# A change to a kernel

A Trainium2 kernel in raw Bass. Each change is traced through the code before it is run; then its result is given, and at the end why.

## The inputs

From the reference program:

~~~python
D_MODEL = 1024
BATCH = 1
SEQ = 512
DEPTH = 1
HEAD_DIM = 64
NSA_HEADS = 8
NSA_KV_HEADS = 2
NSA_REP = NSA_HEADS // NSA_KV_HEADS
CMP_LEN = 32
CMP_STRIDE = 16
CMP_HIDDEN = 256
SLC_LEN = 64
SLC_COUNT = 16
WINDOW = 512
DSA_HEADS = 8
KV_LATENT = 128
IDX_HEADS = 8
IDX_DIM = 64
IDX_TOPK_MAX = 256
N_HEADS_TOTAL = NSA_HEADS + DSA_HEADS
MIX_WIDTH = N_HEADS_TOTAL * HEAD_DIM
N_BUCKETS = 32
BUCKET_EXACT = 16
BUCKET_MAX_DIST = 128
N_EXPERTS = 32
TOP_K = 4
D_EXPERT = D_MODEL
SWIGLU_LIMIT = 7.0
SWIGLU_ALPHA = 1.702
MOE_BLOCK = 128
Q_BLOCK = 128
SLC_Q_BLOCK = 32
FORCE_SCORE = 1e4
LN_EPS = 1e-5
RMS_EPS = 1e-6
DEEPNORM_ALPHA = (2 * DEPTH) ** 0.25
DEEPNORM_BETA = (8 * DEPTH) ** -0.25
IN_COLS = sum(IN_SPLITS)
kernel_name = 'hybrid_nsa_dsa_moe_deepnorm_block'
~~~

The reference program's inputs, by name, type and shape:

~~~text
x: float32 [1, 512, 1024]
c: float32 [1, 1024]
w_ada: float32 [1, 1024, 6144]
b_ada: float32 [1, 6144]
w_in: float32 [1, 1024, 2528]
cmp_k_pos: float32 [1, 32, 64]
cmp_k_w1: float32 [1, 2048, 256]
cmp_k_w2: float32 [1, 256, 64]
cmp_v_pos: float32 [1, 32, 64]
cmp_v_w1: float32 [1, 2048, 256]
cmp_v_w2: float32 [1, 256, 64]
ckv_gain: float32 [1, 128]
kidx_gain: float32 [1, 64]
kidx_bias: float32 [1, 64]
w_uk: float32 [1, 8, 128, 64]
w_uv: float32 [1, 8, 128, 64]
nsa_out_gain: float32 [1, 512]
dsa_out_gain: float32 [1, 512]
rel_bias: float32 [32, 16]
w_out: float32 [1, 1024, 1024]
ln1_gain: float32 [1, 1024]
ln1_bias: float32 [1, 1024]
w_router: float32 [1, 1024, 32]
b_router: float32 [1, 32]
w_gate: float32 [1, 32, 1024, 1024]
b_gate: float32 [1, 32, 1024]
w_up: float32 [1, 32, 1024, 1024]
b_up: float32 [1, 32, 1024]
w_down: float32 [1, 32, 1024, 1024]
b_down: float32 [1, 32, 1024]
ln2_gain: float32 [1, 1024]
ln2_bias: float32 [1, 1024]
~~~

## The kernel

This version passes the check below. Parts that the changes do not touch are left out, as marked.

~~~python
import math
from contextlib import ExitStack
import concourse.bass as bass
import numpy as np
from concourse import mybir
T = 512
D = 1024
P = 128
QT = T // P
KC = D // P
DH = 64
NH = 8
NG = 2
CMP_LEN, CMP_STRIDE = 32, 16
NCMP = (T - CMP_LEN) // CMP_STRIDE + 1
LC = CMP_LEN * DH // P
FH = 256
TOPK_KEYS = min(256, T // 4)
NE = 32
TOPK_EXP = 4
BIG = 1e30
ALPHA = 2 ** 0.25
N_BUCKETS = 32
EW = 1024
MW = 896
IN_COLS = 2528
W_IN_MOVES = [(896, 2048, 128), (1152, 2176, 152), (1816, 2328, 128), (2456, 2456, 72), (1944, 1536, 512)]
# ... lines 28 to 30 left out
QN, KCC, VCC, KSC, KWC, QD, QI, NAT = 0, 512, 640, 768, 896, 1024, 1536, 2048
NATW = 480
N_VS, N_VW, N_GATE, N_CKV, N_KI, N_WI = 0, 128, 256, 280, 408, 472
SLC, WIN, DSA = 0, 1, 2
STEPS = [(b, p, q) for p in range(4) for q in range(QT) for b in (SLC, WIN)]
STEPS += [(DSA, p, q) for p in range(4, NH) for q in range(QT)]
NS = len(STEPS)
CP = 32
NKK = 56
GT = 32
NX = 128
NXL = NX + 4
NOWHERE = 4096
C_ID, C_TRI, C_IOTA, C_CMASK, C_CAUS, C_TV, C_W = 0, 128, 256, 384, 512, 640, 644
M_J, M_IOTA, M_TIE, M_THR, M_K, M_PAR, M_E, M_W = 0, 1, 33, 66, 82, 210, 338, 339
FIRST_A, FIRST_B = 0, 1
def build_layer(nc, a, out):
    f32, bf16, i32, u32 = mybir.dt.float32, mybir.dt.bfloat16, mybir.dt.int32, mybir.dt.uint32
    ALU, ACT, AX = mybir.AluOpType, mybir.ActivationFunctionType, mybir.AxisListType
    ds = bass.ds
    ctx = ExitStack()
    with ctx:
        def sb(name, shape, dt=f32):
            return ctx.enter_context(nc.sbuf_tensor(name, shape, dt))
        def sem(name):
            return ctx.enter_context(nc.semaphore(name))
        arena = sb("arena", [P, 48, D])
        ring = arena[:, 0:24, :]
        att = arena[:, 24:40, :].rearrange("p a b -> p (a b)")
        hT = arena[:, 40:44, :].rearrange("p a (c t) -> p (a c) t", t=T)
        pa = arena[:, 44:48, :].rearrange("p a b -> p (a b)")
        ringf = ring[:, :, :].rearrange("p a b -> p (a b)")
        hTf = hT[:, :, :].rearrange("p a b -> p (a b)")
        w_in = ringf[:, 0:KC * IN_COLS].rearrange("p (k n) -> p k n", k=KC)
        ada1 = att[:, :].rearrange("p (k n) -> p k n", k=KC)
        def part(first, *shape):
            n = 1
            for s in shape:
                n *= s
            v = att[:, first:first + n]
            if len(shape) == 2:
                v = v.rearrange("p (a b) -> p a b", a=shape[0])
            return v
# ... lines 74 to 84 left out
        ada_rows1 = hTf[:, 0:512]
        mixT = hT
        xn = pa[:, :].rearrange("p (q n) -> p q n", q=QT)
        Sb = pa[:, :].rearrange("p (u h n) -> p u h n", u=4, h=2)
        rel = pa[:, 0:2048].rearrange("p (u h n) -> p u h n", u=2, h=2)
        X = pa[:, 2048:4096].rearrange("p (s g t) -> p s g t", s=2, g=NG)
        PT = ringf[:, 16384:19456].rearrange("p (u h n) -> p u h n", u=3, h=2)
# ... lines 92 to 101 left out
        cst = sb("cst", [P, C_W])
        ident = cst[:, C_ID:C_ID + P]
        identb = sb("identb", [P, P], bf16)
        master = sb("master", [P, 4, T])
# ... lines 106 to 111 left out
        cT, siluc = small[:, 0:8], small[:, 8:16]
        badaT, adaT = small[:, 16:32], small[:, 32:48]
        ckvg, kig, kib = small[:, 48:49], small[:, 49:50], small[:, 50:51]
        og = small[:, 52:60]
# ... lines 116 to 127 left out
        w2 = ringf[:, 20224:20480].rearrange("p (s f d) -> p s f d", s=2, f=2)
        wukv = ringf[:, 20480:21504].rearrange("p (s h d) -> p s h d", s=2, h=NH)
        sel_s = ringf[:, 21504:23040].rearrange("p (q t) -> p q t", q=3)
        E_sb = ringf[0:16, 21504:21504 + EW]
        selm = ringf[:, 23040:23808].bitcast(bf16).rearrange("p (q t) -> p q t", q=3)
        ada_bias = ringf[:, 20480:21504].rearrange("p (u n) -> p u n", u=4)
        rst, msq, rtmp = small[:, 580:584], small[:, 584:588], small[:, 588:592]
        ones = ringf[:, 24096:24224]
        cone = ringf[:, 24320:24576].bitcast(bf16)
        banks = ctx.enter_context(nc.psum_tensor("banks", [P, 8, 512], f32))
        bank = [banks[:, n, :] for n in range(8)]
        YB = [(bank[m], bank[n]) for m, n in ((7, 0), (1, 2), (3, 4), (1, 2))]
        XB = [bank[n] for n in (2, 3, 4, 5, 6, 0, 1, 2)]
        e_d = nc.dram_tensor("bias_by_distance", (16, EW), f32).ap()
        w_out = ringf[:, 8192:16384].rearrange("p (k n) -> p k n", k=KC)
        ada_ring = [ringf[:, n * 4096:(n + 1) * 4096].rearrange("p (k n) -> p k n", k=KC) for n in range(4)]
        ada_half = ada_ring + ada_ring
        rows = [att[:, n * D:(n + 1) * D] for n in (0, 1, 2, 3, 6)]
        g1r, sc2r, sh2r, ln1g, ln1b = rows[0:5]
        ln2g, ln2b = arena[:, 24, :], arena[:, 25, :]
        x1 = xn
        yt = ringf[:, 16384:18432].rearrange("p (u n) -> p u n", u=2)
        h2 = ringf[:, 18432:20480].rearrange("p (u n) -> p u n", u=2)
        h2T = ringf[:, 20480:21504].rearrange("p (k t) -> p k t", k=KC)
        ada_part = ringf[:, 22016:22784].rearrange("p (u n) -> p u n", u=3)
# ... lines 153 to 156 left out
        TG = cb[:, 0:198].bitcast(bf16).rearrange("p (q e n) -> p q e n", q=QT, n=3)
# ... lines 158 to 185 left out
        WP = ringf[0:NE, 23328:23408].bitcast(bf16)
# ... lines 187 to 196 left out
        OH = ms[:, 1792:2048].bitcast(bf16).rearrange("p (q n) -> p q n", q=QT)
        def GU(b, k, m):
            return arena[:, 24 * b + 2 * k + m, :]
        def DN(b, q, c):
            return arena[:, 24 * b + 16 + 2 * q + c, :]
        acc = ringf[:, 0:4096].rearrange("p (q n) -> p q n", q=QT)
        ft = ringf[:, 4096:8192].rearrange("p (q n) -> p q n", q=QT)
        ada_d = nc.dram_tensor("conditioning", (3, D), f32).ap()
        h2_d = nc.dram_tensor("moe_input", (4 * T, D // 4), f32).ap()
        acc_d = nc.dram_tensor("moe_output", (4 * T, D // 4), f32).ap()
        h2_rows = h2_d.rearrange("(t j) n -> t (j n)", j=4)
        acc_rows = acc_d.rearrange("(t j) n -> t (j n)", j=4)
        bias_d = nc.dram_tensor("expert_bias", (4 * NE, 768), f32).ap()
        bias_rows_d = bias_d.rearrange("(e j) n -> e j n", j=4)
        loads = {}
        def loaded(name):
            if name not in loads:
                loads[name] = sem("ld_" + name)
            return loads[name]
        chain_s = {k: sem("own_" + k) for k in ("dve", "act", "pool")}
        s_bias = sem("bias_table_ready")
        s_bias_sb = sem("bias_table_in_sbuf")
        s_silu = sem("silu_ready")
        s_xT = sem("xT_ready")
        s_ada = sem("ada_ready")
        s_adaT = sem("ada_columns_ready")
        s_hT = sem("hT_ready")
# ... lines 224 to 257 left out
        s_cT, s_cTev = sem("cmp_T"), sem("cmp_T_in_sbuf")
        s_hTa, s_gsig, s_tab, s_idb = sem("hT_ready_act"), sem("gates_ready"), sem("table_row_ready"), sem("square_bf16_ready")
        s_quart, s_qev = sem("ada_quarters_done"), sem("ada_quarters_in_sbuf")
        s_y, s_yrd = sem("w_out_done"), sem("y_used")
# ... lines 262 to 287 left out
        NPJ = len(proj)
        def w_in_part(col):
            return 0 if col >= NAT else 1 if col >= QI else 4 if col >= QD else 2 if col >= KCC else 3
        def last_step(p):
            return 8 * p + 7 if p < 4 else 4 * p + 19
        def bias_rows(p):
            return (p, p + 4) if p < 4 else (2 * p, 2 * p + 1)
        def half_of(h):
            return slice(h * DH, (h + 1) * DH)
        def index_bank(n):
            return 4 if n % 2 == (n >= 8) else 6
        def pj_scale(i):
            return -0.125 if (i >= 12) else None
        def pj_wait(eng, i):
            if i < 8:
                eng.wait_ge(s_pev[i % 2], i // 2 + 1)
            else:
                eng.wait_ge(s_pev[1], i - 3)
# ... lines 306 to 308 left out
        def _(sp):
            def load(name, dst, src):
                sp.dma_start(dst, src).then_inc(loaded(name), 16)
            def row_load(n, src):
                dst = rows[n] if n < 5 else arena[:, 19 + n, :]
                load("rows", dst, src.to_broadcast([P, D]))
            def ada_load(n):
                c0 = (2, 2, 4, 4, 3, 3, 5, 5)[n] * D + (n % 2) * 512
                load(f"ada{n // 2}", ada_half[n], a["w_ada"][0, :, c0:c0 + 512].rearrange("(k p) n -> p k n", p=P))
            load("cst", cst[:, :], a["k_cst"])
            load("tab", onehot, a["k_onehot"])
            load("tab", tab[0:N_BUCKETS, :], a["rel_bias"])
            with nc.allow_non_contiguous_dma(reason="small vectors with features on partitions"):
                load("bada", cT, a["c"].rearrange("b (k p) -> p (b k)", p=P))
                load("bada", badaT, a["b_ada"][:, 0:2 * D].rearrange("b (k p) -> p (b k)", p=P))
            load("x", xn, a["x"].rearrange("b (q p) n -> p (b q) n", p=P))
            for part2 in range(4):
                load(f"ada{part2}", ada1[:, 2 * part2:2 * part2 + 2, :],
                     a["w_ada"][0, part2 * 256:(part2 + 1) * 256, 0:2 * D].rearrange("(k p) n -> p k n", p=P))
            for src, dst, w in W_IN_MOVES:
                load(f"w_in{w_in_part(dst)}", w_in[:, :, dst:dst + w],
                     a["w_in"][0, :, src:src + w].rearrange("(k p) n -> p k n", p=P))
            with nc.allow_non_contiguous_dma(reason="small vectors with features on partitions"):
                for s, n in enumerate(("cmp_k_pos", "cmp_v_pos")):
                    load("small", pos2[:, s, :], a[n][0].rearrange("(l p2) d -> (p2 d) l", p2=2))
                load("small", ckvg, a["ckv_gain"].rearrange("a p -> p a"))
                for half in range(2):
                    hs = slice(half * DH, (half + 1) * DH)
                    load("small", kig[hs], a["kidx_gain"].rearrange("a p -> p a"))
                    load("small", kib[hs], a["kidx_bias"].rearrange("a p -> p a"))
                for g in range(NG):
                    load("small", og[half_of(g), 0:4], a["nsa_out_gain"][:, 256 * g:256 * g + 256].rearrange("a (j d) -> d (a j)", d=DH))
                load("small", og[:, 4:8], a["dsa_out_gain"].rearrange("a (k p) -> p (a k)", p=P))
            for s, n in enumerate(("w_uk", "w_uv")):
                load("small", wukv[:, s], a[n][0].rearrange("h c d -> c h d"))
            for s, n in enumerate(("cmp_k_w2", "cmp_v_w2")):
                load("small", w2[:, s], a[n][0].rearrange("(f p) d -> p f d", p=P))
            sp.wait_ge(s_bias_sb, 1)
            load("tab", e_d, E_sb[:, :])
            sp.wait_ge(loaded("tab"), 48)
            sp.wait_ge(s_cbsb, 1)
            def masters(p):
                for half in range(2):
                    skewed = bass.AP(tensor=e_d.tensor, offset=bias_rows(p)[half] * EW + MW - T, ap=[[1, P], [1, T]])
                    load(f"master{p % 2}", master[:, 2 * (p % 2) + half, :], skewed)
            def masters_after(p):
                sp.wait_ge(s_ttr, 2 * last_step(p) + 2)
                masters(p + 2)
# ... lines 357 to 362 left out
            pj_wait(sp, 9)
            for s, src in enumerate((kcT, vcT)):
                for g in range(NG):
                    for lp in range(2):
                        sp.dma_start(X[lp * DH:(lp + 1) * DH, s, g, 0:T - 1],
                                     src[g * DH:(g + 1) * DH, lp:T - 1 + lp]).then_inc(s_X, 16)
            sp.wait_ge(s_proj, 12)
            for m in range(2):
# ... lines 371 to 373 left out
            for n in range(4):
                ada_load(n)
            for n, c in enumerate((2, 4, 3, 5)):
                for j in range(4):
                    c0 = c * D + 256 * j
# ... lines 379 to 391 left out
            def row_of(first, n):
                return first + n if type(first) is int else ds(first + n, 1)
            def gate_up_load(k, e, first, m):
                dst = arena[:, row_of(first, 2 * k + m), :]
                if type(first) is not int:
                    dst = dst.rearrange("p a n -> p (a n)")
                src = a["w_up" if m else "w_gate"][0, e].rearrange("a (p k) n -> k p (a n)", k=KC)[k]
                sp.dma_start(dst, src).then_inc(s_wg[k], 16)
            def down_load(q, e, first):
                rows2 = slice(first + 16 + 2 * q, first + 18 + 2 * q) if type(first) is int else ds(first + (16 + 2 * q), 2)
                src = a["w_down"][0, e].rearrange("a (p q c) n -> q p (a c) n", q=4, c=2)[q]
                sp.dma_start(arena[:, rows2, :], src).then_inc(s_wd[q], 16)
            def bias_load(sem_, c0, c1, e, b):
                dst = brow[1:P:GT, b, c0:c1]
                if type(b) is not int:
                    dst = dst.rearrange("p a n -> p (a n)")
                sp.dma_start(dst, bias_rows_d[e, :, c0:c1].rearrange("a j n -> (a j) n")).then_inc(sem_, 16)
            eA, eB = slice(FIRST_A, FIRST_A + 1), slice(FIRST_B, FIRST_B + 1)
            sp.wait_ge(s_quart, 4)
# ... lines 411 to 435 left out
            def second(k):
                if k < 4:
                    sp.wait_ge(s_wg[k], 32)
                for m in range(2):
                    gate_up_load(k, eB, 24, m)
            for k in (2, 4, 5, 6, 7):
                second(k)
            def rows_out(q):
                sp.wait_ge(s_h2, q + 1)
                sp.dma_start(h2_rows[q * P:(q + 1) * P, :], h2[:, q % 2, :]).then_inc(s_h2st[q % 2], 16)
                sp.wait_ge(s_x1, q + 1)
                sp.dma_start(acc_rows[q * P:(q + 1) * P, :], x1[:, q, :]).then_inc(s_zst, 16)
# ... lines 448 to 519 left out
        def _(pool):
            pool.wait_ge(loaded("cst"), 16)
            nc.gpsimd.memset(cone, 1.0)
            nc.gpsimd.memset(ones, 1.0)
            nc.gpsimd.tensor_copy(identb[:, :], ident).then_inc(s_idb, 1)
            pool.wait_ge(s_X, 16 * 8)
            pool.wait_ge(loaded("small"), 16 * 14)
# ... lines 527 to 537 left out
            def link(ins):
                own[0] += 1
                ins.then_inc(chain_s["pool"], 1)
                pool.wait_ge(chain_s["pool"], own[0])
# ... lines 542 to 576 left out
            def gather(ready, free):
                pool.wait_ge(s_idx, ready)
                if free is not None:
                    pool.wait_ge(s_xe, free)
                pool.sem_inc(s_past, 1)
                pool.indirect_dma_start(xg, None, h2_d, bass.IndirectOffsetOnAxis(ap=idx_g, axis=0),
                                        bounds_check=4 * T - 1, oob_is_err=False).then_inc(s_g, 16)
            def nowhere(before):
                if before:
                    pool.wait_ge(s_sc, 16 * before)
                pool.indirect_dma_start(acc_d, bass.IndirectOffsetOnAxis(ap=idx_s, axis=0), yb, None,
                                        bounds_check=4 * T - 1, oob_is_err=False, compute_op=ALU.add).then_inc(s_sc, 16)
            def scatter(moved, weighted, landed):
                pool.wait_ge(s_ix, moved)
                pool.wait_ge(s_yb, weighted)
                pool.wait_ge(s_sc, landed)
                pool.sem_inc(s_past, 1)
                pool.indirect_dma_start(acc_d, bass.IndirectOffsetOnAxis(ap=idx_s, axis=0), yb, None,
                                        bounds_check=4 * T - 1, oob_is_err=False, compute_op=ALU.add).then_inc(s_sc, 16)
# ... lines 596 to 612 left out
            pool.sem_inc(s_past, 1)
        @block.tensor
        def _(pe):
            pe.wait_ge(loaded("tab"), 32)
            pe.wait_ge(s_tab, 1)
            for n in range(2):
                nc.tensor.matmul(bank[n][0:16, :], tab[0:33, :], onehot[:, n * 512:(n + 1) * 512],
                                 start=True, stop=True).then_inc(s_bias, 1)
            for n in range(17):
                last = nc.tensor.matmul(bank[7][:, n * NH:(n + 1) * NH], onehot[:, 384 + 16 * n:384 + 16 * n + P], tab[0:33, 0:NH],
                                        start=True, stop=True)
            last.then_inc(s_cb, 1)
            pe.wait_ge(loaded("x"), 16)
            pe.wait_ge(loaded("cst"), 16)
            def x_transposes(k):
                for q in range(QT):
                    last = nc.tensor.transpose(XB[k][:, q * P:(q + 1) * P],
                                               xn[:, q, k * P:(k + 1) * P], ident)
                last.then_inc(s_xT, 1)
            for k in range(5):
                x_transposes(k)
            pe.wait_ge(s_bias_sb, 1)
            for k in range(5, 7):
                x_transposes(k)
            pe.wait_ge(s_silu, 2)
            pe.wait_ge(s_cbsb, 1)
            for k in range(KC):
                if k % 2 == 0:
                    pe.wait_ge(loaded(f"ada{k // 2}"), 16)
                for c in range(4):
                    last = nc.tensor.matmul(bank[7][32 * c:32 * c + 32, :], siluc[:, k:k + 1].to_broadcast([P, 32]),
                                            ada1[:, k, c * 512:(c + 1) * 512], start=(k == 0), stop=(k == KC - 1))
            last.then_inc(s_quart, 1)
            pe.wait_ge(s_qev, 1)
            for j in range(4):
                last = nc.tensor.transpose(bank[7][:, j * P:(j + 1) * P], ada_rows1[:, j * P:(j + 1) * P], ident)
            last.then_inc(s_ada, 1)
            pe.wait_ge(s_hT, 1)
            x_transposes(7)
            pe.wait_ge(s_hT, 4)
            pe.wait_ge(s_hTa, 4)
            def index_pair(n):
                q, hp = n // 4 + 1, n % 4
                for hh in range(2):
                    last = nc.tensor.matmul(bank[index_bank(n) + hh][:, 0:(q + 1) * P], qiT[half_of(hh), hp, q * P:(q + 1) * P],
                                            kiT[half_of(hh), 0:(q + 1) * P], start=True, stop=True)
                last.then_inc(s_is, 1)
            def after_projection(i):
                if i == 6:
                    pe.wait_ge(s_nat, 1)
                    for q in range(QT):
                        nc.tensor.transpose(bank[4][:, q * P:(q + 1) * P], nat[:, q, N_CKV:N_CKV + P], ident)
                        last = nc.tensor.transpose(bank[5][:, q * P:(q + 1) * P], kin[:, q, :], ident)
                    last.then_inc(s_ctr, 1)
                if i == 8:
# ... lines 668 to 702 left out
                if i == 18:
                    pe.wait_ge(s_gel, 1)
                    pe.wait_ge(s_kvev, 5)
                    for f in range(2):
                        last = nc.tensor.transpose(bank[4][:, f * P:(f + 1) * P], gelu[:, f * P:(f + 1) * P], ident)
                    last.then_inc(s_gT, 1)
                if i == 19:
                    pe.wait_ge(s_gTev, 1)
                    pe.wait_ge(s_kvev, 8)
                    pe.wait_ge(loaded("small"), 16 * 14)
                    for g in range(NG):
                        for f in range(2):
                            nc.tensor.matmul(bank[5][half_of(g), 0:CP], w2[:, 0, f, :], geluT[:, f, CP * g:CP * g + CP],
                                             start=(f == 0), stop=(f == 1))
                        for j in range(4):
                            for f in range(2):
                                last = nc.tensor.matmul(bank[4][CP * j:CP * j + CP, g * DH:(g + 1) * DH],
                                                        geluT[:, f, 2 * CP + CP * g:2 * CP + CP * g + CP], w2[:, 1, f, :],
                                                        start=(f == 0), stop=(f == 1))
                    last.then_inc(s_cmp, 1)
            for i, (tr, where, _dst) in enumerate(proj):
                if i in (0, 4, 8, 12, 16):
                    pe.wait_ge(loaded(f"w_in{i // 4}"), 16 * sum(w_in_part(m[1]) == i // 4 for m in W_IN_MOVES))
                if i >= 4:
                    pj_wait(pe, i - 4)
                b = bank[i % 4]
                for k in range(KC):
                    if not tr:
                        last = nc.tensor.matmul(b[:, 0:NATW], hT[:, k, where * P:(where + 1) * P],
                                                w_in[:, k, NAT:NAT + NATW], start=(k == 0), stop=(k == KC - 1))
                        continue
                    last = nc.tensor.matmul(b[:, :], w_in[:, k, where:where + P], hT[:, k, :], start=(k == 0), stop=(k == KC - 1))
                last.then_inc(s_proj, 1)
                after_projection(i)
# ... lines 737 to 745 left out
            def quarters_part(i, m):
                if m == 0:
                    pe.wait_ge(loaded(f"ada{i}"), 48)
                    pe.wait_ge(s_qev, i + 1)
                for k in (2 * m, 2 * m + 1):
                    for j in range(4):
                        last = nc.tensor.matmul(bank[7][32 * j:32 * j + 32, 0:256], siluc[:, k:k + 1].to_broadcast([P, 32]),
                                                ada_half[2 * i + j // 2][:, k, (j % 2) * 256:(j % 2 + 1) * 256],
                                                start=(k == 0), stop=(k == KC - 1))
                if m == 3:
                    last.then_inc(s_quart, 1)
# ... lines 757 to 770 left out
            def roots_spread(n):
                pe.wait_ge(s_rt, n + 1)
                for q in range(QT):
                    last = nc.tensor.matmul(bank[4 if n else 7][:, q * P:(q + 1) * P], rst[:, q:q + 1].to_broadcast([P, P]), ident,
                                            start=True, stop=True)
                last.then_inc(s_rb, 1)
            def mixed(q, n, k0, k1):
                for k in range(k0, k1):
                    pe.wait_ge(s_mix, k + 1 if k >= 4 else 4)
                    last = nc.tensor.matmul(YB[q][n][:, :], mixT[:, k, q * P:(q + 1) * P], w_out[:, k, n * 512:(n + 1) * 512],
                                            start=(k == 0), stop=(k == KC - 1))
                if k1 == KC:
                    last.then_inc(s_y, 1)
            def beside(s):
                if s in (6, 8):
                    g = (s - 6) // 2
                    pe.wait_ge(s_cN, g + 1)
                    for q in range(QT):
                        last = nc.tensor.transpose(bank[7 - g][:, q * P:(q + 1) * P], Pc[g][:, q * P:(q + 1) * P], ident)
                    last.then_inc(s_cT, 1)
                if s == 38:
# ... lines 792 to 821 left out
            def transposes(s):
                q = STEPS[s][2]
                pe.wait_ge(s_nrm, 2 * s + 2)
                if s:
                    pe.wait_ge(s_Tev, s)
                for half in range(2):
                    for kb in range(q + 1):
                        last = nc.tensor.transpose(bank[3 + half][:, kb * P:(kb + 1) * P], Sb[:, s % 4, half, kb * P:(kb + 1) * P], ident)
                last.then_inc(s_T, 1)
# ... lines 831 to 917 left out
            def slots():
                for q in range(QT):
                    last = nc.tensor.matmul(bank[4][:, 0:6], OH[:, q, :], TGk[:, q, :], start=(q == 0), stop=(q == QT - 1))
                last.then_inc(s_rtm, 1)
# ... lines 922 to 929 left out
            def strip(j):
                return slice(GT * j, GT * j + GT)
            def quarter(j):
                return slice(256 * j, 256 * j + 256)
            def two(v):
                return v.rearrange("p (m n) -> p m n", m=2)
            def gate_up(b, k, landed):
                pe.wait_ge(s_wg[k], landed)
                for j in range(4):
                    last = nc.tensor.matmul(two(bank[2 * b][strip(j), :]), hTe[:, k, :],
                                            arena[:, 24 * b + 2 * k:24 * b + 2 * k + 2, quarter(j)],
                                            start=False, stop=(k == KC - 1), skip_group_check=True)
                last.then_inc(s_a if k == KC - 1 else s_gu, 1)
            def down(b, q, landed):
                pe.wait_ge(s_wd[q], landed)
                for c in range(2):
                    for j in range(4):
                        last = nc.tensor.matmul(bank[2 * b + 1][strip(j), 0:256], actT[:, q, c, :], DN(b, q, c)[:, quarter(j)],
                                                start=False, stop=(q == 3 and c == 1), skip_group_check=True)
                last.then_inc(s_c if q == 3 else s_dn, 1)
            def down_begins(b, landed, ready):
                pe.wait_ge(s_at, ready)
                pe.wait_ge(s_db, ready)
                for q in (0, 1):
                    down(b, q, landed)
# ... lines 955 to 964 left out
            def land(m):
                return pe.value_load(land_i[0:1, ds(m, 1)], min_val=0, max_val=NE - 1)
            def next_slots(m):
                pe.wait_ge(s_oh, m + 3)
                pe.wait_ge(s_idx, m + 2)
                slots()
            def gate_up_begins(b, m, at):
                pe.wait_ge(s_gb, m + 1)
                pe.wait_ge(s_xe, m + 1)
                for k in range(6):
                    gate_up(b, k, at * 32 + 32)
            def second_half(b, m, at, at1):
                down_begins(1 - b, at1 * 16 + 16, m)
                for k in (6, 7):
                    gate_up(b, k, at * 32 + 32)
            def rest_of_down(b, at):
                for q in (2, 3):
                    down(b, q, at * 16 + 16)
# ... lines 983 to 1005 left out
            for q in (2, 3):
                down(0, q, 16 * NE)
            down_begins(1, 16 * NE, n_items)
            for q in (2, 3):
                down(1, q, 16 * NE)
        @block.scalar
        def _(act):
            act.wait_ge(loaded("bada"), 32)
            nc.scalar.activation(siluc, cT, ACT.Sigmoid).then_inc(s_silu, 1)
            act.wait_ge(s_quart, 1)
            nc.scalar.activation(ada_rows1, bank[7][:, :], ACT.Copy).then_inc(s_qev, 1)
            act.wait_ge(s_adaT, 2)
            for k in (1, 3, 5, 7):
                act.wait_ge(s_xT, k + 1)
                nc.scalar.activation(hT[:, k, :], XB[k][:, :], ACT.Identity, bias=adaT[:, k:k + 1],
                                     scale=adaT[:, 8 + k:9 + k]).then_inc(s_hTa, 1)
            def projected(i):
                act.wait_ge(s_proj, i + 1)
                dst = proj[i][2]
                src = bank[i % 4][:, 0:dst.shape[-1]]
                sc = pj_scale(i)
                nc.scalar.activation(dst, src, ACT.Copy, scale=1.0 if sc is None else sc).then_inc(s_pev[1], 1)
            def relu_pair(n):
                w = (n // 4 + 2) * P
                act.wait_ge(s_is, n + 1)
                if n >= 2:
                    act.wait_ge(s_isc, 2 * n - 2)
                nc.scalar.activation(rel[:, n % 2, :, 0:w], banks[:, index_bank(n):index_bank(n) + 2, 0:w], ACT.Relu).then_inc(s_relu, 1)
            def after_projection(i):
# ... lines 1035 to 1041 left out
                if i == 7:
                    act.wait_ge(s_ctr, 1)
                    act.wait_ge(loaded("small"), 16 * 14)
                    nc.scalar.activation(ckvT, bank[4][:, :], ACT.Copy, scale=ckvg).then_inc(s_cev, 1)
                    nc.scalar.activation(kiT, bank[5][:, :], ACT.Identity, scale=kig, bias=kib).then_inc(s_cev, 1)
                if i in (8, 9, 10, 11):
                    relu_pair(2 * i - 16)
# ... lines 1049 to 1055 left out
                if i == 15:
                    relu_pair(9)
                    act.wait_ge(s_ga, 1)
                    nc.scalar.activation(gt1, gt1, ACT.Tanh, scale=math.sqrt(2 / math.pi)).then_inc(s_gt, 1)
                    relu_pair(10)
                if i == 16:
# ... lines 1062 to 1073 left out
            def pair_out(p):
                if p < 4:
                    act.wait_ge(s_O, p + 1)
                else:
                    act.wait_ge(s_PV, last_step(p) + 1)
                nc.scalar.activation(mixT[:, p, :], bank[5 + p % 2][:, :], ACT.Copy).then_inc(s_oev, 1)
            def beside(s):
                if s in (2, 4):
                    g = (s - 2) // 2
                    act.wait_ge(s_cSub, g + 1)
                    nc.scalar.activation(Pc[g], Pc[g], ACT.Exp, scale=-1.0).then_inc(s_cExp, 1)
                if s in (7, 9):
                    g = (s - 7) // 2
                    act.wait_ge(s_cT, g + 1)
                    nc.scalar.activation(PcT[g], bank[7 - g][:, :], ACT.Copy).then_inc(s_cTev, 1)
                for p in range(NH - 1):
                    if s == last_step(p) + 4:
                        pair_out(p)
            for s in range(NS + 2):
                if s < NS:
                    n = (STEPS[s][2] + 1) * P
                    for u in (2 * s, 2 * s + 1):
                        act.wait_ge(s_ttr, u + 1)
                        nc.scalar.activation(Sb[:, s % 4, u % 2, 0:n], Sb[:, s % 4, u % 2, 0:n], ACT.Exp, scale=-1.0, bias=umin[:, u:u + 1],
                                             accum_out=usum[:, u:u + 1]).then_inc(s_exp, 1)
                beside(s)
# ... lines 1100 to 1106 left out
            def h2T_evac(q):
                act.wait_ge(s_rT, q + 1)
                if q:
                    act.wait_ge(s_rl, q)
                for n in range(2):
                    nc.scalar.activation(h2T[:, 4 * n:4 * n + 4, :], bank[5 + n][:, :].rearrange("p (k t) -> p k t", k=4), ACT.Copy).then_inc(s_rTev, 1)
# ... lines 1113 to 1118 left out
            for q in range(QT):
                if q == QT - 1:
                    h2T_evac(3)
                act.wait_ge(s_rnm, q + 1)
                nc.scalar.activation(ex4[:, q, :], lg[:, q, :], ACT.Exp, bias=rsm[:, 0, q:q + 1]).then_inc(s_rex, 1)
            def sigmoid(read, free):
                act.wait_ge(s_gdr, read)
                act.wait_ge(s_pr, free)
                nc.scalar.activation(sig, gcl, ACT.Sigmoid, scale=1.702).then_inc(s_sig, 1)
            act.wait_ge(s_tables, 1)
            n_items = act.value_load(ends_i[0:1, 0:1], min_val=NE, max_val=NX)
# ... lines 1130 to 1137 left out
            def link(ins):
                own[0] += 1
                ins.then_inc(chain_s["act"], 1)
                act.wait_ge(chain_s["act"], own[0])
            def root(q, scale):
                nc.scalar.activation(lnr[:, 0, q:q + 1], lnr[:, 0, q:q + 1], ACT.Sqrt, scale=scale).then_inc(s_lr, 1)
            for q in range(1, QT):
                act.wait_ge(s_al[q], 16)
                link(nc.scalar.activation(ft[:, q, :], acc[:, q, :], ACT.Copy, accum_out=lnst[:, q, 0:1]))
                link(nc.scalar.activation(lnmv[:, q, 0:1], lnst[:, q, 0:1], ACT.Copy, scale=-1.0 / D))
                if q == 1:
                    act.wait_ge(s_lv, QT + 1)
                    root(0, 1.0)
                link(nc.scalar.activation(ft[:, q, :], acc[:, q, :], ACT.Square, bias=lnmv[:, q, 0:1], accum_out=lnst[:, q, 1:2]))
                link(nc.scalar.activation(lnr[:, 0, q:q + 1], lnst[:, q, 1:2], ACT.Copy, scale=1.0 / D, bias=1e-5))
                root(q, 1.0)
        @block.vector
        def _(dve):
            own = [0]
            def link(ins):
                own[0] += 1
                ins.then_inc(chain_s["dve"], 1)
                dve.wait_ge(chain_s["dve"], own[0])
# ... lines 1161 to 1164 left out
            for n in range(2):
                dve.wait_ge(s_bias, n + 1)
                last = nc.vector.tensor_copy(E_sb[:, n * 512:(n + 1) * 512], bank[n][0:16, :])
            last.then_inc(s_bias_sb, 1)
            nc.vector.memset(cbias[:, 0:25, :], BIG)
            dve.wait_ge(s_cb, 1)
            nc.vector.tensor_copy(cbias[:, 25:41, :], bank[7][:, 0:128].rearrange("p (n h) -> p n h", h=NH))
            nc.vector.tensor_copy(cbias[:, 41:NKK, :], bank[7][:, 128:136].unsqueeze(1).to_broadcast([P, NKK - 41, NH])).then_inc(s_cbsb, 1)
            dve.wait_ge(s_ada, 1)
            dve.wait_ge(loaded("bada"), 32)
            cols = bank[7][:, :].rearrange("p (j c r) -> p c j r", j=4, c=4)[:, :, :, 0]
            def four(v):
                return v.rearrange("p (c j) -> p c j", c=2)
            nc.vector.tensor_tensor(four(adaT[:, 0:8]), cols[:, 0:2, :], four(badaT[:, 0:8]), ALU.add).then_inc(s_adaT, 1)
            nc.vector.scalar_tensor_tensor(four(adaT[:, 8:16]), cols[:, 2:4, :], 1.0, four(badaT[:, 8:16]), ALU.add, ALU.add).then_inc(s_adaT, 1)
            dve.wait_ge(s_adaT, 2)
            for k in (0, 2, 4, 6):
                dve.wait_ge(s_xT, k + 1)
                nc.vector.tensor_scalar(hT[:, k, :], XB[k][:, :], adaT[:, 8 + k:9 + k], adaT[:, k:k + 1],
                                        ALU.mult, ALU.add).then_inc(s_hT, 1)
            for i in range(0, 8, 2):
                dve.wait_ge(s_proj, i + 1)
                dst = proj[i][2]
                src = bank[i % 4][:, 0:dst.shape[-1]]
                nc.vector.tensor_copy(dst, src).then_inc(s_pev[0], 1)
                if i == 2:
                    pj_wait(dve, 1)
                    pj_wait(dve, 2)
                    pj_wait(dve, 3)
                    for q in range(QT):
                        c = nat[:, q, N_CKV:N_CKV + P]
                        nc.vector.tensor_tensor_reduce(out=score[:, q * P:(q + 1) * P], in0=c, in1=c, scale=1.0, scalar=0.0,
                                                       op0=ALU.mult, op1=ALU.add, accum_out=ss4[:, q:q + 1])
                        last = nc.vector.bn_stats(st[:, q, :], nat[:, q, N_KI:N_KI + DH])
# ... lines 1199 to 1235 left out
            def gelu_argument():
                dve.wait_ge(s_hid, 1)
                link(nc.vector.tensor_copy(gelu, bank[4][:, 0:FH]))
                link(nc.vector.tensor_tensor(gt1, gelu, gelu, ALU.mult))
                link(nc.vector.tensor_scalar(gt1, gt1, 0.044715, 1.0, ALU.mult, ALU.add))
                nc.vector.tensor_tensor(gt1, gt1, gelu, ALU.mult).then_inc(s_ga, 1)
            def gelu_product():
                dve.wait_ge(s_gt, 1)
                link(nc.vector.tensor_scalar(gt1, gt1, 0.5, 0.5, ALU.mult, ALU.add))
                nc.vector.tensor_tensor(gelu, gelu, gt1, ALU.mult).then_inc(s_gel, 1)
# ... lines 1246 to 1296 left out
            def quads(v):
                return v.rearrange("p (q j c) -> p q j c", q=QT, j=4)
            def cmp_shift(g):
                dve.wait_ge(s_cS, 1)
                cb = bass.AP(tensor=cbias[:, :, :].tensor, offset=31 * NH + 4 * g,
                             ap=[list(cbias[:, :, :].ap[0]), [8 * NH, QT], [1, 4], [-NH, CP]])
                link(nc.vector.tensor_tensor(quads(Pc[g]), quads(bank[7 - g][:, :]), cb, ALU.add))
                link(nc.vector.tensor_reduce(cm[:, 0, :, :], quads(Pc[g]), AX.X, ALU.min))
                nc.vector.tensor_tensor(quads(Pc[g]), quads(Pc[g]), cm[:, 0, :, :].unsqueeze(3).to_broadcast([P, QT, 4, CP]),
                                        ALU.subtract).then_inc(s_cSub, 1)
            def cmp_sum(g):
                dve.wait_ge(s_cExp, g + 1)
                cmask = cst[:, C_CMASK:C_CMASK + QT * CP].rearrange("p (q c) -> p q c", q=QT).unsqueeze(2).to_broadcast([P, QT, 4, CP])
                link(nc.vector.tensor_tensor(quads(Pc[g]), quads(Pc[g]), cmask, ALU.mult))
                link(nc.vector.tensor_reduce(cm[:, 1, :, :], quads(Pc[g]), AX.X, ALU.add))
            def cmp_weight(g):
                link(nc.vector.scalar_tensor_tensor(cm[:, 2, :, :], cm[:, 1, :, :], 0.0, cm[:, 1, :, :], ALU.is_equal, ALU.add))
                link(nc.vector.reciprocal(cm[:, 3, :, :], cm[:, 2, :, :]))
                gates = gsig[:, :, 12 * g:12 * g + 12].rearrange("p q (j b) -> p q j b", b=3)[:, :, :, 0]
                link(nc.vector.tensor_tensor(cm[:, 3, :, :], cm[:, 3, :, :], gates, ALU.mult))
                nc.vector.tensor_tensor(quads(Pc[g]), quads(Pc[g]), cm[:, 3, :, :].unsqueeze(3).to_broadcast([P, QT, 4, CP]),
                                        ALU.mult).then_inc(s_cN, 1)
            def quarters_used(n):
                dve.wait_ge(loaded("ada_bias"), 256)
                dve.wait_ge(s_quart, n + 2)
                nc.vector.scalar_tensor_tensor(ada_part[:, n, :] if n < 3 else G2, bank[7][:, 0:256], 0.0 if n == 2 else 1.0,
                                               ada_bias[:, n, :], ALU.add, ALU.add).then_inc(s_qev, 1)
            def mean_squares(n):
                dve.wait_ge(s_ss, n + 1)
                link(nc.vector.tensor_scalar(msq, bank[3 if n else 7][:, 0:QT], 1.0 / 512, 1e-6, ALU.mult, ALU.add))
                link(nc.vector.tensor_scalar(rst.bitcast(i32), msq.bitcast(i32), -0.5, float(0x5f3759df), ALU.mult, ALU.add))
            def newton(last):
                link(nc.vector.tensor_tensor(rtmp, rst, rst, ALU.mult))
                link(nc.vector.scalar_tensor_tensor(rtmp, rtmp, -0.5, msq, ALU.mult, ALU.mult))
                ins = nc.vector.scalar_tensor_tensor(rst, rtmp, 1.5, rst, ALU.add, ALU.mult)
                if last:
                    ins.then_inc(s_rt, 1)
                else:
                    link(ins)
            def scaled(n, first, end):
                dve.wait_ge(s_rb, n + 1)
                for k in range(4 * n + first, 4 * n + end):
                    nc.vector.scalar_tensor_tensor(mixT[:, k, :], mixT[:, k, :], og[:, k:k + 1], bank[4 if n else 7][:, :],
                                                   ALU.mult, ALU.mult).then_inc(s_mix, 1)
# ... lines 1341 to 1371 left out
            scaled(1, 0, 4)
            def statistics(src, q):
                for half in range(2):
                    last = nc.vector.bn_stats(lnst[:, q, half * 6:(half + 1) * 6], src[:, half * 512:(half + 1) * 512])
                link(last)
                link(nc.vector.bn_aggr(lnmv[:, q, :], lnst[:, q, :].rearrange("p (a b) -> p a b", a=2)))
                return nc.vector.tensor_scalar(lnr[:, 0, q:q + 1], lnmv[:, q, 1:2], 1e-5, None, ALU.add)
            def choice(q):
                dve.wait_ge(s_rl, q + 1)
                nc.vector.tensor_tensor(lg[:, q, :], bank[7][:, 0:NE], b_rt, ALU.add).then_inc(s_rlv, 1)
                dve.wait_ge(s_rlv, q + 1)
                link(nc.vector.max(m8[:, q, :], lg[:, q, :]))
                nc.vector.tensor_scalar(rsm[:, 0, q:q + 1], m8[:, q, 0:1], -1.0, None, ALU.mult).then_inc(s_rnm, 1)
                nc.vector.tensor_scalar(eq4[:, q, :], lg[:, q, :], m8[:, q, 3:4], None, ALU.is_equal)
                link(nc.vector.tensor_scalar(sel[:, q, :], lg[:, q, :], m8[:, q, 3:4], 0.0, ALU.is_gt, ALU.add, accum_out=rsm[:, 1, q:q + 1]))
                nc.vector.tensor_scalar(rsm[:, 2, q:q + 1], rsm[:, 1, q:q + 1], -1.0, float(TOPK_EXP), ALU.mult, ALU.add)
                link(nc.vector.tensor_tensor_scan(cum4[:, q, :], cone[:, 0:NE], eq4[:, q, :], 0.0, ALU.mult, ALU.add))
                link(nc.vector.scalar_tensor_tensor(cum4[:, q, :], cum4[:, q, :], rsm[:, 2, q:q + 1], eq4[:, q, :], ALU.is_le, ALU.mult))
                link(nc.vector.tensor_tensor(sel[:, q, :], sel[:, q, :], cum4[:, q, :], ALU.add))
                nc.vector.tensor_copy(selb[:, q, :], sel[:, q, :]).then_inc(s_selb, 1)
            dve.wait_ge(loaded("x"), 32)
            dve.wait_ge(loaded("rows"), 80)
            for q in range(QT):
                t = yt[:, q % 2, :]
                if q >= 2:
                    dve.wait_ge(s_x1, q - 1)
                    dve.wait_ge(s_h2, q - 1)
                for half in range(2):
                    hs = slice(half * 512, (half + 1) * 512)
                    dve.wait_ge(s_y, 2 * q + half + 1)
                    last = nc.vector.tensor_tensor(t[:, hs], YB[q][half][:, :], g1r[:, hs], ALU.mult)
                last.then_inc(s_yrd, 1)
                dve.wait_ge(s_yrd, q + 1)
# ... lines 1405 to 1421 left out
            def rows_transposed(landed):
                dve.wait_ge(s_g, landed)
                nc.vector.transpose(hTe, xg.rearrange("p (t k) -> p k t", k=KC)).then_inc(s_xe, 1)
            def activations_transposed(ready, free):
                dve.wait_ge(s_act, ready)
                dve.wait_ge(s_c, free)
                nc.vector.transpose(actT, gcl.rearrange("p (t q c) -> p q c t", q=4, c=2)).then_inc(s_at, 1)
            def one_hot(e):
                for q in range(QT):
                    nc.vector.tensor_scalar(OH[:, q, :].rearrange("p (j t) -> p j t", j=4), iota4, posr[:, q, e], backv, ALU.subtract, ALU.is_equal)
                nc.vector.tensor_scalar(backv, backv, -0.5 * GT, None, ALU.add)
                nc.vector.tensor_copy(TGk[:, :, 3:6], TG[:, :, e, :].rearrange("p q a n -> p q (a n)")).then_inc(s_oh, 1)
            def moved_on(summed, before, after, weighted):
                dve.wait_ge(s_idx, summed)
                dve.wait_ge(s_ws, before)
                nc.vector.tensor_copy(held, val[:, 0:3, :]).then_inc(s_val, 1)
                dve.wait_ge(s_val, after)
                dve.wait_ge(s_yb, weighted)
                nc.vector.tensor_copy(val[:, 1:4, :], held).then_inc(s_ws, 1)
            def slot_values(done, after):
                dve.wait_ge(s_rtm, done)
                nc.vector.tensor_reduce(val[:, 0, 1:2], bank[4][:, 3:6], AX.X, ALU.add)
                nc.vector.tensor_reduce(slot_tok, bank[4][:, 0:3], AX.X, ALU.add).then_inc(s_val, 1)
                dve.wait_ge(s_val, after)
                nc.vector.tensor_scalar(idx_g, slot_tok, 4.0, moe_cst[:, M_J:M_J + 1], ALU.mult, ALU.add)
                nc.vector.tensor_scalar(val[:, 0, 0:1], slot_tok, 4.0, moe_cst[:, M_J:M_J + 1], ALU.mult, ALU.add).then_inc(s_idx, 1)
            def scatter_indices(moved, landed):
                dve.wait_ge(s_ws, moved)
                dve.wait_ge(s_sc, landed)
                nc.vector.tensor_copy(idx_s, val[:, 3, 0:1]).then_inc(s_ix, 1)
            def weighted(b, moved, free):
                dve.wait_ge(s_ws, moved)
                dve.wait_ge(s_sc, free)
                nc.vector.scalar_tensor_tensor(yb, bank[2 * b + 1][:, 0:256], val[:, 3, 1:2], G2, ALU.mult, ALU.mult).then_inc(s_yb, 1)
            def gate_up_bias(b, landed, read):
                dve.wait_ge(s_bg, landed)
                dve.wait_ge(s_urd, read)
                dve.sem_inc(s_dpast, 1)
                nc.vector.stream_shuffle(bank[2 * b][:, :], brow[:, b, 0:512], [1] * GT).then_inc(s_gb, 1)
            def down_bias(b, landed, read):
                dve.wait_ge(s_bd, landed)
                dve.wait_ge(s_yb, read)
                dve.sem_inc(s_dpast, 1)
                nc.vector.stream_shuffle(bank[2 * b + 1][:, 0:256], brow[:, b, 512:768], [1] * GT).then_inc(s_db, 1)
            def load_of(m):
                return dve.value_load(land_i[0:1, ds(m, 1)], min_val=0, max_val=NE - 1) * 16 + 16
            def expert_of(k):
                return ds(dve.value_load(item_i[0:1, k], min_val=0, max_val=NE), 1)
# ... lines 1470 to 1515 left out
            n_row, key_row, key_col, n_col = n33[:, 0:NE], key[:, 0:NE], key[:, NE:NE + 1], n33[:, NE:NE + 1]
            def total_where(mask, dst):
                link(nc.vector.tensor_tensor_reduce(out=tC, in0=mask, in1=n_row, scale=1.0, scalar=0.0,
                                                    op0=ALU.mult, op1=ALU.add, accum_out=dst))
            def row_of(col, dst):
                link(nc.vector.transpose(dst, col.to_broadcast([NE, NE])))
            link(nc.vector.tensor_tensor(steps, bank[6][0:NE, 0:NE + 1].unsqueeze(2).to_broadcast([NE, NE + 1, 16]),
# ... lines 1523 to 1658 left out
def kernel(**inputs):
# ... lines 1660 to 1663 left out
    for name, value in list(inputs.items()) + list(constants().items()):
        value = np.ascontiguousarray(value)
        arrays[f"in_{name}"] = value
        aps[name] = nc.dram_tensor(f"in_{name}", value.shape, mybir.dt.from_np(value.dtype), kind="ExternalInput").ap()
    out = nc.dram_tensor("out", (1, T, D), mybir.dt.float32, kind="ExternalOutput").ap()
# ... lines 1669 to 1672 left out
~~~

## The check

Each version is built for the chip and then run in the instruction-level simulator with its race detector on. The run must end, and the outputs must be finite and agree with the reference within bounds. A version can fail by a data race, a semaphore race, a deadlock, NaN or inf, wrong values, a read of memory that it has not written, or a refusal by the build. The simulator fills memory that was never written with NaN and refuses most reads of bytes that still belong to an earlier tile.

## Change 1, to the kernel above

~~~diff
--- before.py
+++ after.py
@@ -137,7 +137,7 @@
         banks = ctx.enter_context(nc.psum_tensor("banks", [P, 8, 512], f32))
         bank = [banks[:, n, :] for n in range(8)]
         YB = [(bank[m], bank[n]) for m, n in ((7, 0), (1, 2), (3, 4), (1, 2))]
-        XB = [bank[n] for n in (2, 3, 4, 5, 6, 0, 1, 2)]
+        XB = [(bank[m], bank[n]) for m, n in ((4, 5), (6, 7), (2, 3), (4, 5))]
         e_d = nc.dram_tensor("bias_by_distance", (16, EW), f32).ap()
         w_out = ringf[:, 8192:16384].rearrange("p (k n) -> p k n", k=KC)
         ada_ring = [ringf[:, n * 4096:(n + 1) * 4096].rearrange("p (k n) -> p k n", k=KC) for n in range(4)]
@@ -321,11 +321,13 @@
             with nc.allow_non_contiguous_dma(reason="small vectors with features on partitions"):
                 load("bada", cT, a["c"].rearrange("b (k p) -> p (b k)", p=P))
                 load("bada", badaT, a["b_ada"][:, 0:2 * D].rearrange("b (k p) -> p (b k)", p=P))
-            load("x", xn, a["x"].rearrange("b (q p) n -> p (b q) n", p=P))
+            load("x", xn[:, 0, :], a["x"][0, 0:P, :])
             for part2 in range(4):
                 load(f"ada{part2}", ada1[:, 2 * part2:2 * part2 + 2, :],
                      a["w_ada"][0, part2 * 256:(part2 + 1) * 256, 0:2 * D].rearrange("(k p) n -> p k n", p=P))
-            for src, dst, w in W_IN_MOVES:
+            for n, (src, dst, w) in enumerate(W_IN_MOVES):
+                if n == 4:
+                    load("x", xn[:, 1:QT, :], a["x"][0, P:T, :].rearrange("(q p) n -> p q n", p=P))
                 load(f"w_in{w_in_part(dst)}", w_in[:, :, dst:dst + w],
                      a["w_in"][0, :, src:src + w].rearrange("(k p) n -> p k n", p=P))
             with nc.allow_non_contiguous_dma(reason="small vectors with features on partitions"):
@@ -624,16 +626,11 @@
             last.then_inc(s_cb, 1)
             pe.wait_ge(loaded("x"), 16)
             pe.wait_ge(loaded("cst"), 16)
-            def x_transposes(k):
-                for q in range(QT):
-                    last = nc.tensor.transpose(XB[k][:, q * P:(q + 1) * P],
-                                               xn[:, q, k * P:(k + 1) * P], ident)
+            def x_transposes(q):
+                for k in range(KC):
+                    last = nc.tensor.transpose(XB[q][k // 4][:, (k % 4) * P:(k % 4 + 1) * P], xn[:, q, k * P:(k + 1) * P], ident)
                 last.then_inc(s_xT, 1)
-            for k in range(5):
-                x_transposes(k)
-            pe.wait_ge(s_bias_sb, 1)
-            for k in range(5, 7):
-                x_transposes(k)
+            x_transposes(0)
             pe.wait_ge(s_silu, 2)
             pe.wait_ge(s_cbsb, 1)
             for k in range(KC):
@@ -647,10 +644,6 @@
             for j in range(4):
                 last = nc.tensor.transpose(bank[7][:, j * P:(j + 1) * P], ada_rows1[:, j * P:(j + 1) * P], ident)
             last.then_inc(s_ada, 1)
-            pe.wait_ge(s_hT, 1)
-            x_transposes(7)
-            pe.wait_ge(s_hT, 4)
-            pe.wait_ge(s_hTa, 4)
             def index_pair(n):
                 q, hp = n // 4 + 1, n % 4
                 for hh in range(2):
@@ -721,6 +714,17 @@
                                                         start=(f == 0), stop=(f == 1))
                     last.then_inc(s_cmp, 1)
             for i, (tr, where, _dst) in enumerate(proj):
+                if i == 0:
+                    pe.wait_ge(s_bias_sb, 1)
+                if i == 1:
+                    pe.wait_ge(loaded("x"), 32)
+                    pe.wait_ge(s_adaT, 2)
+                    x_transposes(1)
+                    x_transposes(2)
+                    x_transposes(3)
+                if i < QT:
+                    pe.wait_ge(s_hT, 4 * i + 4)
+                    pe.wait_ge(s_hTa, 4 * i + 4)
                 if i in (0, 4, 8, 12, 16):
                     pe.wait_ge(loaded(f"w_in{i // 4}"), 16 * sum(w_in_part(m[1]) == i // 4 for m in W_IN_MOVES))
                 if i >= 4:
@@ -1015,10 +1019,11 @@
             act.wait_ge(s_quart, 1)
             nc.scalar.activation(ada_rows1, bank[7][:, :], ACT.Copy).then_inc(s_qev, 1)
             act.wait_ge(s_adaT, 2)
-            for k in (1, 3, 5, 7):
-                act.wait_ge(s_xT, k + 1)
-                nc.scalar.activation(hT[:, k, :], XB[k][:, :], ACT.Identity, bias=adaT[:, k:k + 1],
-                                     scale=adaT[:, 8 + k:9 + k]).then_inc(s_hTa, 1)
+            for q in range(QT):
+                act.wait_ge(s_xT, q + 1)
+                for k in range(4, KC):
+                    nc.scalar.activation(hT[:, k, q * P:(q + 1) * P], XB[q][1][:, (k - 4) * P:(k - 3) * P], ACT.Identity, bias=adaT[:, k:k + 1],
+                                         scale=adaT[:, 8 + k:9 + k]).then_inc(s_hTa, 1)
             def projected(i):
                 act.wait_ge(s_proj, i + 1)
                 dst = proj[i][2]
@@ -1178,10 +1183,11 @@
             nc.vector.tensor_tensor(four(adaT[:, 0:8]), cols[:, 0:2, :], four(badaT[:, 0:8]), ALU.add).then_inc(s_adaT, 1)
             nc.vector.scalar_tensor_tensor(four(adaT[:, 8:16]), cols[:, 2:4, :], 1.0, four(badaT[:, 8:16]), ALU.add, ALU.add).then_inc(s_adaT, 1)
             dve.wait_ge(s_adaT, 2)
-            for k in (0, 2, 4, 6):
-                dve.wait_ge(s_xT, k + 1)
-                nc.vector.tensor_scalar(hT[:, k, :], XB[k][:, :], adaT[:, 8 + k:9 + k], adaT[:, k:k + 1],
-                                        ALU.mult, ALU.add).then_inc(s_hT, 1)
+            for q in range(QT):
+                dve.wait_ge(s_xT, q + 1)
+                for k in range(4):
+                    nc.vector.tensor_scalar(hT[:, k, q * P:(q + 1) * P], XB[q][0][:, k * P:(k + 1) * P], adaT[:, 8 + k:9 + k], adaT[:, k:k + 1],
+                                            ALU.mult, ALU.add).then_inc(s_hT, 1)
             for i in range(0, 8, 2):
                 dve.wait_ge(s_proj, i + 1)
                 dst = proj[i][2]
@@ -1389,7 +1395,7 @@
                 link(nc.vector.scalar_tensor_tensor(cum4[:, q, :], cum4[:, q, :], rsm[:, 2, q:q + 1], eq4[:, q, :], ALU.is_le, ALU.mult))
                 link(nc.vector.tensor_tensor(sel[:, q, :], sel[:, q, :], cum4[:, q, :], ALU.add))
                 nc.vector.tensor_copy(selb[:, q, :], sel[:, q, :]).then_inc(s_selb, 1)
-            dve.wait_ge(loaded("x"), 32)
+            dve.wait_ge(loaded("x"), 48)
             dve.wait_ge(loaded("rows"), 80)
             for q in range(QT):
                 t = yt[:, q % 2, :]
~~~

### Trace

1. The hunks in order.
- `XB`: eight single banks become four bank pairs, (4,5), (6,7), (2,3), (4,5), one pair per token block q.
- SP: the one `x` load becomes `xn[:, 0, :]`, followed later by `xn[:, 1:QT, :]` just before `W_IN_MOVES[4]`. Both increment `loaded("x")` by 16.
- PE: `x_transposes(q)` makes eight transposes per block, and only block 0 is made early.
- PE: the late `x_transposes(7)` goes, with the waits `s_hT` 1, `s_hT` 4 and `s_hTa` 4.
- PE projection loop: `s_bias_sb` at i = 0; `x` >= 32, `s_adaT` 2 and blocks 1 to 3 at i = 1; `s_hT` and `s_hTa` >= 4i+4 for i < 4.
- ACT: 16 activations of 128 columns, k = 4..7, from `XB[q][1]`.
- DVE: 16 `tensor_scalar` instructions, k = 0..3, from `XB[q][0]`.
- DVE: the late wait on `x` goes from 32 to 48.

2. Shapes. `XB[q][k // 4][:, (k % 4) * P:(k % 4 + 1) * P]` gives k = 0 bank first, columns 0:128; k = 3, 384:512; k = 4 second bank, 0:128; k = 7, 384:512. ACT reads `(k - 4) * P:(k - 3) * P`, which is 0:128 for k = 4 and 384:512 for k = 7. DVE reads `k * P:(k + 1) * P`. Source and destination match, both are [128,128] fp32, and each k keeps its scale and bias columns. The transpose of `xn[:, q, k-block]` puts features on partitions and tokens q*128.. on columns, which is where `hT[:, k, q * P:(q + 1) * P]` stores it.

3. Do the banks collide on their first uses? Block 0 uses banks 4 and 5. Before it, the printed PE work touched banks 0, 1 and 7 only. The ada matmuls and transposes use bank 7, so DVE and ACT evacuating block 0 are on other banks.

Projection 0 writes bank 0, which DVE read for `E_sb`. The moved `pe.wait_ge(s_bias_sb, 1)` at i = 0 covers that read, and bank 1's as well, because the increment hangs on the second copy on DVE's in-order queue.

4. Blocks 1 to 3. Block 1 writes banks 6 and 7. Bank 7 was last read by the two `adaT` instructions on DVE, each incrementing `s_adaT`. `pe.wait_ge(s_adaT, 2)` orders them. ACT's read of bank 7 precedes the `s_qev` that PE already waited on.

Block 2 uses banks 2 and 3, untouched since the start. Block 3 reuses 4 and 5, read for block 0. At i = 0 PE waited for `s_hT` >= 4 and `s_hTa` >= 4, exactly the four DVE and four ACT reads of block 0. These reuses are ordered.

5. Then the projections. Projection 1 waits for 8 and 8 and writes bank 1. Projection 2 waits for 12 and 12, after block 2's readers, and writes bank 2. Projection 3 waits for 16 and 16 and writes bank 3. Banks 4 and 5 are next written at i = 6, after all 16 of each count. No PSUM conflict is found here.

6. Does the new interleaving deadlock? DVE, after block 0, waits for `s_xT` 2, which PE gives at i = 1, after projection 0. Projection 0 needs only block 0's `hT`, the weights and `s_bias_sb`, and DVE gives `s_bias_sb` before its `s_ada` wait. DVE and ACT evacuate projection results only after all four blocks, and PE calls `pj_wait(pe, i - 4)` only from i = 4. SP issues both `x` loads before its first wait, `sp.wait_ge(s_bias_sb, 1)`, so `x` >= 32 is reachable. No cycle appears.

7. Is `hT` whole when each projection reads it? For the untransposed rows, the operand is `hT[:, k, where * P:(where + 1) * P]`. The list `proj` is left out, so whether its first four entries have `where` = 0..3 is not settled by a printed line. The printed `if i < QT` waits agree with that order, as does DVE's use of `nat` at i = 2 after `pj_wait(dve, 3)`. From i = 4 all blocks are complete.

`ada_rows1` is `hTf[:, 0:512]`, so it aliases `hT[:, 0, :]`. DVE writes there only after `dve.wait_ge(s_ada, 1)`, whose producer is PE's last transpose reading it. That hazard is closed.

8. `xn` lies in `pa`, shared with `rel`, `X` and `Sb`. The copies into `X` follow `pj_wait(sp, 9)`, hence projections that come after block 3's transposes. `rel` is written by `relu_pair` from i = 8. Neither can meet the later transposes or the second `x` load, which PE awaited with `x` >= 32.

9. Now the `x` semaphore itself. SP issues `load("x", xn[:, 0, :], ...)`, then four ada loads, four `w_in` loads, then `load("x", xn[:, 1:QT, :], ...)`, with no wait between. Both add 16 to the same semaphore. PE does `pe.wait_ge(loaded("x"), 16)` and then reads `xn[:, 0, :]`.

Which increments can make 16? Each load adds its 16 as separate increments from the engines it uses. The Trainium skill's DMA page states that engines finish independently, that completion is not FIFO per issuing engine, and that when two DMAs in flight share a semaphore, a wait for the first one's count can pass on the later one's early completions. With 128 partitions on both sides of both loads, each spreads over 16 engines. Fourteen engines finished with the first load plus two of those also finished with the second make 16, while two shares of block 0 have not landed.

10. Does something order the second load after PE's wait? That would need an SP wait between the two loads on something that follows PE's wait. The printed SP lines from one load to the other hold only `load` calls. The eight intervening transfers run on the same engines but increment other semaphores. They make the overlap unlikely in time, yet they order nothing across engines. The suspicion stands.

11. Contrast with the other printed shared semaphores. `tab` is waited at 32 after two loads, and its third load follows `sp.wait_ge(s_bias_sb, 1)`, which depends on PE having passed that wait. `bada` is waited at its full 32, `small` at 16 * 14, and `w_in` parts at the sum of their moves. The old `x` had one early load, waited at 16. A partial count with both loads outstanding is new here.

12. The remaining counts. `x` >= 32 at i = 1 covers both early loads in full. The later `x` load is in left-out SP lines; the old total of 32 implies one more, making 48, which DVE now awaits. Left-out lines that might wait on `s_hT`, `s_hTa` or `s_xT` cannot be settled, though the larger final counts of `s_hT` and `s_hTa` would not block a lower wait.

13. Forecast: banks, shapes and the order of engines hold. The fault is `pe.wait_ge(loaded("x"), 16)`, which increments of either of two unordered loads can meet. It is the first wait on `x` and is present on every schedule as a semaphore hazard, ahead of any wrong value, since the timing would normally deliver block 0 first. A semaphore race should be reported. The residual doubt is whether the detector treats two loads on one queue as ordered.

Verdict before the run: it fails with a semaphore race (chance of passing: 14 in 100).

### Result

The version failed with a semaphore race.

~~~text
SemaphoreRace: PE (I-850) waits for semaphore $232 ld_x >= 16, which can be met by SP (I-57) (incremented it to 16) and also by SP (I-66) (incremented it to 32): on hardware the wait may pass after either.
~~~

## Trying a fix

Step 9 found this: SP (I-57) is the load of `xn[:, 0, :]`, SP (I-66) that of `xn[:, 1:QT, :]`, and both feed `ld_x` before PE (I-850) waits for 16. The second load needs its own semaphore, which keeps block 0 early without stalling SP.

~~~diff
--- before.py
+++ after.py
@@ -328,5 +328,5 @@
             for n, (src, dst, w) in enumerate(W_IN_MOVES):
                 if n == 4:
-                    load("x", xn[:, 1:QT, :], a["x"][0, P:T, :].rearrange("(q p) n -> p q n", p=P))
+                    load("x_rest", xn[:, 1:QT, :], a["x"][0, P:T, :].rearrange("(q p) n -> p q n", p=P))
                 load(f"w_in{w_in_part(dst)}", w_in[:, :, dst:dst + w],
                      a["w_in"][0, :, src:src + w].rearrange("(k p) n -> p k n", p=P))
@@ -718,5 +718,5 @@
                     pe.wait_ge(s_bias_sb, 1)
                 if i == 1:
-                    pe.wait_ge(loaded("x"), 32)
+                    pe.wait_ge(loaded("x_rest"), 16)
                     pe.wait_ge(s_adaT, 2)
                     x_transposes(1)
@@ -1396,5 +1396,5 @@
                 link(nc.vector.tensor_tensor(sel[:, q, :], sel[:, q, :], cum4[:, q, :], ALU.add))
                 nc.vector.tensor_copy(selb[:, q, :], sel[:, q, :]).then_inc(s_selb, 1)
-            dve.wait_ge(loaded("x"), 48)
+            dve.wait_ge(loaded("x"), 32)
             dve.wait_ge(loaded("rows"), 80)
             for q in range(QT):
~~~

Each early load now has a semaphore that PE awaits in full, so neither can fill the other's count. DVE's late wait returns to 32, the total of block 0's load and the likely left-out reload, as in the passing version. The new risks are one more semaphore, whose room cannot be counted from the printed lines, and a left-out wait or write that the split of `hT` upset. Neither shows a definite fault. Chance of passing: 79 in 100.

The patched version passed the check.

The run confirms that separate semaphores remove the race, that the build had room for one more, and that the split of `hT` passes; it was not run on a chip. The patch cures the fault and adds no wait. It gives up one semaphore and keeps the early start on block 0. That DVE's 32 rests on a left-out reload of `x` was a guess, marked as likely. No other printed place needs mending.

## Why change 1 failed

The rule is in the Trainium skill's DMA page: a load's 16 arrives as separate increments from engines that finish independently, so two loads in flight on one semaphore can fill a count together. Before the change, one early load filled all of `xn`. The later `x` load is not printed, nor what orders it. On a chip the wait could pass before block 0 has landed: the page reports such stale reads, observed on trn2 in one test program. This kernel was not run there.

The trace in hindsight. The forecast was right. Steps 9 and 10 decided it, and both hold: one semaphore, a wait at 16, and no SP wait among the four ada loads and four `w_in` loads in between. The result settles step 13's doubt whether the detector takes two loads on one queue as ordered: for these two loads and this wait it does not. Step 7 leaned on the unprinted `proj` and step 12 on the unprinted later `x` load. The patched version keeps the banks, shapes and order of steps 2 to 6, with the one wait at i = 1 moved to the new semaphore, and the check found no fault there.

To carry over. When one load is split in two so that a consumer can start on the first part, check whether both parts increment one semaphore. If they do, the second load must be ordered after the consumer's wait for the partial count or after the first load's full count. If it is ordered after neither, that partial count does not show that the first part has landed.
